# A change to a kernel

A Trainium2 kernel in Tile. Each change is traced through the code before it is run; then its result is given, and at the end why.

## The inputs

From the reference program:

~~~python
D_MODEL = 2048
BATCH = 1
SEQ = 256
DEPTH = 1
GRID_W = 64
CTX_LEN = 256
HEAD_DIM = 128
F_GROUPS = 4
F_W = F_GROUPS * HEAD_DIM
NA_HEADS = 8
NA_W = NA_HEADS * HEAD_DIM
NA_KH = 8
NA_KW = 16
C_GROUPS = 4
C_W = C_GROUPS * HEAD_DIM
CHUNK = 128
D_FF = 5632
CONV_W = 3
EPS = 1e-6
NEG_INF = -1e30
OFF_F = 0
OFF_Q = OFF_F + F_W
OFF_K = OFF_Q + NA_W
OFF_V = OFF_K + NA_W
OFF_C = OFF_V + NA_W
OFF_GATE = OFF_C + 2 * C_W
IN_W = OFF_GATE + 3 * D_MODEL
kernel_name = "hybrid_fourier_natten_gmlp_dit_block"
_first_inputs = setup_inputs
_narrow_inputs = setup_inputs
~~~

## The kernel

This version passes the check below.

~~~python
from contextlib import ExitStack
import concourse.bass as bass
import concourse.tile as tile
from concourse import mybir
from concourse._compat import with_exitstack
from concourse.masks import make_identity
F32 = mybir.dt.float32
F32R = mybir.dt.float32r
AF = mybir.ActivationFunctionType
ALU = mybir.AluOpType
AX = mybir.AxisListType
PSUM = bass.MemoryType.PSUM
P = 128
D = 2048
KT = D // P
T = 256
NT = T // P
NH = 8
FF = 5632
FT = FF // P
CH = [11, 11, 11, 11]
DN_SPLIT = [6, 5]
NB = D // 512
EPS = 1e-6
KH = 6
SCALE = float(P) ** -0.5
@with_exitstack
def block_kernel(ctx: ExitStack, tc: tile.TileContext, a: dict):
    nc = tc.nc
    act, dve, pe = nc.scalar, nc.vector, nc.tensor
    const = ctx.enter_context(tc.tile_pool(name="const", bufs=1))
    rawp = ctx.enter_context(tc.tile_pool(name="rawp", bufs=3))
    spl = ctx.enter_context(tc.tile_pool(name="spl", bufs=3))
    tmp = ctx.enter_context(tc.tile_pool(name="tmp", bufs=9))
    small = ctx.enter_context(tc.tile_pool(name="small", bufs=4))
    ps = ctx.enter_context(tc.tile_pool(name="ps", bufs=8, space=PSUM))
    def psum():
        return ps.tile([P, 512], F32, name="ps_t", tag="ps")
    def t2k():
        return tmp.tile([P, 512], F32, name="t2k", tag="t2k")
    def t1k():
        return tmp.tile([P, T], F32, name="t1k", tag="t1k", bufs=4)
    def load_raw(ap):
        n = ap.shape[-1]
        r = rawp.tile([P, 4096], F32, name="raw", tag="raw")
        nc.sync.dma_start(r[:, :n], ap)
        return r
    def split(src, hi, lo):
        act.copy(hi, src)
        dve.tensor_tensor(lo, src, hi.bitcast(F32), op=ALU.subtract)
    def split_w(src, n):
        hi = spl.tile([P, 1024], F32R, name="whi", tag="whi")
        lo = spl.tile([P, 1024], F32R, name="wlo", tag="wlo")
        split(src, hi[:, :n], lo[:, :n])
        return hi, lo
    def mm3(out, l_hi, l_lo, r_hi, r_lo, start, stop):
        pe.matmul(out, l_hi, r_hi, start=start, stop=False)
        pe.matmul(out, l_hi, r_lo, start=False, stop=False)
        pe.matmul(out, l_lo, r_hi, start=False, stop=stop)
    ident = const.tile([P, P], F32, name="ident")
    make_identity(nc, ident)
    ones = const.tile([P, P], F32, name="ones")
    nc.gpsimd.memset(ones, 1.0)
    eps = const.tile([P, 1], F32, name="eps")
    nc.gpsimd.memset(eps, EPS)
    def load_const(name, shape):
        t = const.tile(shape, F32, name=name + "_sb")
        nc.gpsimd.dma_start(t, a[name])
        return t
    cc = load_const("cc", [P, KT, 2])
    sel = load_const("sel", [4, 2])
    adab = load_const("adab", [P, 4, KT, 2])
    nw = load_const("nw", [P, 2, KT, 2])
    convs = load_const("convs", [P, FT, 4])
    bst = load_const("bst", [P, 4])
    sc = const.tile([P, KT, 2], F32, name="sc")
    act.activation(sc, cc, AF.Silu)
    cst = const.tile([P, KT, 4], F32R, name="cst")
    act.copy(cst[:, :, 0:2], sc)
    dve.tensor_tensor(cst[:, :, 2:4], sc, cst[:, :, 0:2].bitcast(F32), op=ALU.subtract)
    rb_pool = ctx.enter_context(tc.tile_pool(name="rb", bufs=1, side="left"))
    rb_hi = rb_pool.tile([P, KT, T], F32R, name="rb_hi")
    rb_lo = rb_pool.tile([P, KT, T], F32R, name="rb_lo")
    ra_stack = ExitStack()
    ra_pool = ra_stack.enter_context(tc.tile_pool(name="ra", bufs=1, side="right"))
    ra_hi = ra_pool.tile([P, KT, T], F32R, name="ra_hi")
    ra_lo = ra_pool.tile([P, KT, T], F32R, name="ra_lo")
    x_stack = ExitStack()
    xp = x_stack.enter_context(tc.tile_pool(name="xp", bufs=1))
    xs = xp.tile([P, KT, 512], F32, name="xs")
    for i in range(4):
        nc.sync.dma_start(xs[:, 4 * i:4 * i + 4, :], a["xct"][:, 4 * i:4 * i + 4, :])
    ssq = psum()
    for k in range(KT):
        sq = t2k()
        act.activation(sq, xs[:, k, :], AF.Square)
        pe.matmul(ssq, ones, sq, start=(k == 0), stop=(k == KT - 1))
    rstd_x = xp.tile([P, 512], F32, name="rstd_x")
    act.activation(rstd_x, ssq, AF.Sqrt, bias=eps, scale=1.0 / D)
    dve.reciprocal(rstd_x, rstd_x)
    kps = [psum() for _ in range(KH)]
    wk_raw = None
    for g in range(8):
        pm = psum()
        for half in range(2):
            raw = load_raw(a["ada_e"][g, half])
            for c in range(4):
                hi, lo = split_w(raw[:, c * 1024:(c + 1) * 1024], 1024)
                for j in range(2):
                    kk = half * 8 + c * 2 + j
                    pe.matmul(pm[0:4], cst[:, kk, :], hi[:, j * 512:(j + 1) * 512], start=(kk == 0), stop=False)
                    pe.matmul(pm[0:4], cst[:, kk, :], lo[:, j * 512:(j + 1) * 512], start=False, stop=(kk == KT - 1))
        rows = t2k()
        act.copy(rows[0:4], pm[0:4])
        pc = psum()
        for j in range(4):
            pe.matmul(pc[:, 2 * j:2 * j + 2], rows[0:4, j * P:(j + 1) * P], sel, start=True, stop=True)
        mod = small.tile([P, 8], F32, name="mod", tag="mod")
        dve.tensor_tensor(mod[:, 0:4], pc[:, 0:4], adab[:, 0, 2 * g:2 * g + 2, :].rearrange("p k b -> p (k b)"), op=ALU.add)
        dve.tensor_tensor(mod[:, 4:8], pc[:, 4:8], adab[:, 1, 2 * g:2 * g + 2, :].rearrange("p k b -> p (k b)"), op=ALU.add)
        dve.scalar_tensor_tensor(mod[:, 4:8], mod[:, 4:8], 1.0, nw[:, 0, 2 * g:2 * g + 2, :].rearrange("p k b -> p (k b)"),
                                 op0=ALU.add, op1=ALU.mult)
        if g % 2 == 0:
            wk_raw = load_raw(a["wk6"][g // 2])
        for j in range(2):
            k = 2 * g + j
            xn = t2k()
            dve.tensor_tensor(xn, xs[:, k, :], rstd_x, op=ALU.mult)
            h = t2k()
            for s, (r_hi, r_lo) in enumerate(((ra_hi, ra_lo), (rb_hi, rb_lo))):
                act.activation(h[:, s * T:(s + 1) * T], xn[:, s * T:(s + 1) * T], AF.Identity,
                               bias=mod[:, 2 * j + s:2 * j + s + 1], scale=mod[:, 4 + 2 * j + s:5 + 2 * j + s])
                split(h[:, s * T:(s + 1) * T], r_hi[:, k, :], r_lo[:, k, :])
            q4 = (g % 2) * 2 + j
            hi, lo = split_w(wk_raw[:, q4 * KH * P:(q4 + 1) * KH * P], KH * P)
            for h_ in range(KH):
                for s, (r_hi, r_lo) in enumerate(((ra_hi, ra_lo), (rb_hi, rb_lo))):
                    out = kps[h_][:, s * T:(s + 1) * T]
                    st = (k == 0 and s == 0)
                    en = (k == KT - 1 and s == 1)
                    w_hi = hi[:, h_ * P:(h_ + 1) * P]
                    w_lo = lo[:, h_ * P:(h_ + 1) * P]
                    pe.matmul(out, w_hi, r_hi[:, k, :], start=st, stop=False, skip_group_check=True)
                    pe.matmul(out, w_hi, r_lo[:, k, :], start=False, stop=False, skip_group_check=True)
                    pe.matmul(out, w_lo, r_hi[:, k, :], start=False, stop=en, skip_group_check=True)
    x_stack.close()
    att_stack = ExitStack()
    attp = att_stack.enter_context(tc.tile_pool(name="attp", bufs=1, side="left"))
    kT = attp.tile([P, NH, 512], F32, name="kT")
    v = attp.tile([P, 4, NH * P], F32, name="v")
    for h_ in range(KH):
        act.copy(kT[:, h_, :], kps[h_])
    streams = ((ra_hi, ra_lo), (rb_hi, rb_lo))
    def proj_b(ap, ncol, strs, evac):
        nt = ncol // P
        raw = load_raw(ap)
        outs = [[psum() for _ in strs] for _ in range(nt)]
        step = 1024 // ncol
        for c in range(KT // step):
            hi, lo = split_w(raw[:, c * 1024:(c + 1) * 1024], 1024)
            for kk in range(step):
                k = c * step + kk
                for j in range(nt):
                    o = kk * ncol + j * P
                    for s, (r_hi, r_lo) in enumerate(strs):
                        mm3(outs[j][s][:, 0:T], hi[:, o:o + P], lo[:, o:o + P], r_hi[:, k, :], r_lo[:, k, :],
                            k == 0, k == KT - 1)
        for j in range(nt):
            for s in range(len(strs)):
                evac(j, s, outs[j][s])
    def proj_a(aps, nk, lhs, ntt, evac):
        outs = [psum() for _ in range(ntt)]
        total = sum(nk)
        k = 0
        for ap, n in zip(aps, nk):
            raw = load_raw(ap)
            for c in range(0, n, 2):
                m = min(2, n - c)
                hi, lo = split_w(raw[:, c * 512:(c + m) * 512], m * 512)
                for kk in range(m):
                    for t in range(ntt):
                        l_hi, l_lo = lhs(k, t)
                        mm3(outs[t], l_hi, l_lo, hi[:, kk * 512:(kk + 1) * 512], lo[:, kk * 512:(kk + 1) * 512],
                            k == 0, k == total - 1)
                    k += 1
        for t in range(ntt):
            evac(t, outs[t])
    def lhs_of(hi, lo):
        return lambda k, t: (hi[:, k, t * P:(t + 1) * P], lo[:, k, t * P:(t + 1) * P])
    lhs_h = lhs_of(ra_hi, ra_lo)
    lhs_hc = lhs_of(rb_hi, rb_lo)
    def lhs_all(k, t):
        return lhs_h(k, t) if t < NT else lhs_hc(k, t - NT)
    def ev_k(j, s, o):
        act.copy(kT[:, KH + j, s * T:(s + 1) * T], o[:, 0:T])
    proj_b(a["wk2"], 2 * P, streams, ev_k)
    for nb in range(2):
        def ev_v(t, o, nb=nb):
            act.copy(v[:, t, nb * 512:(nb + 1) * 512], o)
        proj_a([a["wv"][nb, 0], a["wv"][nb, 1]], [8, 8], lhs_all, 4, ev_v)
    def ada_sum(blk, width=512):
        acc = tmp.tile([P, 512], F32, name="acc", tag="acc", bufs=2)
        for half in range(2):
            raw = load_raw(a["ada_l"][blk, half])
            for kk in range(8):
                k = half * 8 + kk
                w = raw[:, kk * 512:(kk + 1) * 512]
                if k == 0:
                    dve.tensor_scalar(acc, w, sc[:, k, 0:1], None, op0=ALU.mult)
                else:
                    dve.scalar_tensor_tensor(acc, w, sc[:, k, 0:1], acc, op0=ALU.mult, op1=ALU.add)
        return acc
    def ada_row(dst, blk, brow):
        acc = ada_sum(blk)
        br = t2k()[0:1]
        nc.gpsimd.dma_start(br, a["adab_rows"][brow])
        o = psum()
        pe.matmul(o, ones, acc, start=True, stop=False)
        pe.matmul(o, ones[0:1, :], br, start=False, stop=True)
        act.copy(dst, o)
    mod2 = const.tile([P, 2, KT], F32, name="mod2")
    def ada_col(which, blk, b):
        acc = ada_sum(blk)
        o = psum()
        for j in range(4):
            pe.matmul(o[:, j:j + 1], acc[:, j * P:(j + 1) * P], ones[:, 0:1], start=True, stop=True)
        dst = mod2[:, which, 4 * b:4 * b + 4]
        dve.tensor_tensor(dst, o[:, 0:4], adab[:, 2 + which, 4 * b:4 * b + 4, 0], op=ALU.add)
        if which == 1:
            dve.scalar_tensor_tensor(dst, dst, 1.0, nw[:, 1, 4 * b:4 * b + 4, 0], op0=ALU.add, op1=ALU.mult)
    qT = None
    for h_ in range(NH):
        if h_ % 2 == 0:
            qT = attp.tile([P, 2, T], F32, name="qT", tag="qT", bufs=2)
            def ev_q(j, s, o, qT=qT):
                act.activation(qT[:, j, :], o[:, 0:T], AF.Copy, scale=SCALE)
            proj_b(a["wq"][h_ // 2], 2 * P, streams[0:1], ev_q)
        pT = [t2k() for _ in range(NT)]
        for t in range(NT):
            bias = t1k()
            nc.sync.dma_start(bias, a["bias"][h_, t])
            s_ = psum()
            pe.matmul(s_, qT[:, h_ % 2, t * P:(t + 1) * P], kT[:, h_, :], start=True, stop=True)
            dve.tensor_tensor(s_[:, 0:T], s_[:, 0:T], bias, op=ALU.add)
            nmax = small.tile([P, 1], F32, name="nmax", tag="nmax")
            dve.reduce_max(nmax, s_, axis=AX.X, negate=True)
            e = t2k()
            den = small.tile([P, 1], F32, name="den", tag="den")
            act.activation(e, s_, AF.Exp, bias=nmax, scale=1.0, accum_out=den)
            dve.reciprocal(den, den)
            dve.tensor_scalar(e, e, den, None, op0=ALU.mult)
            tp = psum()
            for j in range(4):
                pe.transpose(tp[:, j * P:(j + 1) * P], e[:, j * P:(j + 1) * P], ident)
            dve.tensor_copy(pT[t], tp)
        o = psum()
        for t in range(NT):
            for j in range(4):
                pe.matmul(o[:, t * P:(t + 1) * P], v[:, j, h_ * P:(h_ + 1) * P], pT[t][:, j * P:(j + 1) * P],
                          start=(j == 0), stop=(j == 3))
        split(o[:, 0:T], rb_hi[:, 4 + h_, :], rb_lo[:, 4 + h_, :])
    dft_n = []
    for t in range(NT):
        w = t2k()
        nc.sync.dma_start(w, a["dft_n"][t])
        dft_n.append(w)
    w = t2k()
    nc.sync.dma_start(w[:, 0:2 * P], a["dft_h"])
    dft_h = w[:, 0:2 * P].rearrange("p (a b) -> p a b", a=2)
    f_sb = [None, None]
    def ev_f(t, o):
        f_sb[t] = t2k()
        act.copy(f_sb[t], o)
    proj_a([a["wf"][0], a["wf"][1]], [8, 8], lhs_h, NT, ev_f)
    for g in range(4):
        o = psum()
        for t in range(NT):
            pe.matmul(o, f_sb[t][:, g * P:(g + 1) * P], dft_n[t], start=(t == 0), stop=(t == NT - 1))
        ab = t2k()
        act.copy(ab, o)
        y = psum()
        pe.matmul(y[:, 0:T], dft_h[:, 0, :], ab[:, 0:T], start=True, stop=False)
        pe.matmul(y[:, 0:T], dft_h[:, 1, :], ab[:, T:2 * T], start=False, stop=True)
        split(y[:, 0:T], rb_hi[:, g, :], rb_lo[:, g, :])
    gnw = t2k()
    nc.sync.dma_start(gnw, a["gnw"])
    w = t2k()
    nc.sync.dma_start(w, a["wst"])
    wst = w.rearrange("p (g i) -> p g i", g=4)
    u = [None, None]
    vz = [None, None]
    def ev_u(t, o):
        u[t] = t2k()
        act.activation(u[t], o, AF.Gelu)
    def ev_vz(t, o):
        vz[t] = t2k()
        act.activation(vz[t], o, AF.Gelu)
    proj_a([a["wz"][1, 0], a["wz"][1, 1]], [8, 8], lhs_h, NT, ev_vz)
    proj_a([a["wz"][0, 0], a["wz"][0, 1]], [8, 8], lhs_h, NT, ev_u)
    for t in range(NT):
        st = small.tile([P, 4, 6], F32, name="st", tag="st")
        ag = small.tile([P, 4, 2], F32, name="ag", tag="ag")
        sd = small.tile([P, 4], F32, name="sd", tag="sd")
        for g in range(4):
            dve.bn_stats(st[:, g, :], vz[t][:, g * P:(g + 1) * P])
            dve.bn_aggr(ag[:, g, :], st[:, g, :])
        act.activation(sd, ag[:, :, 1], AF.Sqrt, bias=eps, scale=1.0)
        dve.reciprocal(sd, sd)
        for g in range(4):
            dve.tensor_scalar(vz[t][:, g * P:(g + 1) * P], vz[t][:, g * P:(g + 1) * P], ag[:, g, 0:1], sd[:, g:g + 1],
                              op0=ALU.subtract, op1=ALU.mult)
        dve.tensor_tensor(vz[t], vz[t], gnw, op=ALU.mult)
        sp = psum()
        for g in range(4):
            pe.matmul(sp[:, g * P:(g + 1) * P], wst[:, g, :], vz[t][:, g * P:(g + 1) * P], start=True, stop=True)
        for g in range(4):
            dve.scalar_tensor_tensor(u[t][:, g * P:(g + 1) * P], sp[:, g * P:(g + 1) * P], bst[:, g:g + 1],
                                     u[t][:, g * P:(g + 1) * P], op0=ALU.add, op1=ALU.mult)
        tp = psum()
        for g in range(4):
            pe.transpose(tp[:, g * P:(g + 1) * P], u[t][:, g * P:(g + 1) * P], ident)
        split(tp.rearrange("p (g t) -> p g t", g=4), rb_hi[:, 12:16, t * P:(t + 1) * P], rb_lo[:, 12:16, t * P:(t + 1) * P])
    att_stack.close()
    g1_stack = ExitStack()
    g1p = g1_stack.enter_context(tc.tile_pool(name="g1p", bufs=1, side="left"))
    g1 = g1p.tile([P, D], F32, name="g1")
    m_stack = ExitStack()
    mp = m_stack.enter_context(tc.tile_pool(name="mp", bufs=1, side="left"))
    m_hi = mp.tile([P, KT, T], F32R, name="m_hi")
    m_lo = mp.tile([P, KT, T], F32R, name="m_lo")
    lhs_b = lhs_of(rb_hi, rb_lo)
    for nb in range(NB):
        gate = {}
        for br in range(3):
            def ev_g(t, o, br=br):
                gate[br, t] = t2k()
                act.activation(gate[br, t], o, AF.Sigmoid)
            proj_a([a["wg"][nb, br, 0], a["wg"][nb, br, 1]], [8, 8], lhs_h, NT, ev_g)
            base, n, ap = ((0, 4, a["wbr"][nb, 0][:, 0:2048]), (4, 8, a["wbr"][nb, 1]),
                           (12, 4, a["wbr"][nb, 0][:, 2048:4096]))[br]
            def ev_b(t, o, br=br):
                dve.tensor_tensor(gate[br, t], gate[br, t], o, op=ALU.mult)
                if br > 0:
                    dve.tensor_tensor(gate[0, t], gate[0, t], gate[br, t], op=ALU.add)
            proj_a([ap], [n], lambda k, t, base=base: lhs_b(base + k, t), NT, ev_b)
        for t in range(NT):
            tp = psum()
            for j in range(4):
                pe.transpose(tp[:, j * P:(j + 1) * P], gate[0, t][:, j * P:(j + 1) * P], ident)
            split(tp.rearrange("p (g t) -> p g t", g=4), m_hi[:, 4 * nb:4 * nb + 4, t * P:(t + 1) * P],
                  m_lo[:, 4 * nb:4 * nb + 4, t * P:(t + 1) * P])
        ada_row(g1[:, nb * 512:(nb + 1) * 512], nb, nb)
        ada_col(0, 4 + nb, nb)
        ada_col(1, 8 + nb, nb)
    ra_stack.close()
    fp = ctx.enter_context(tc.tile_pool(name="fp", bufs=1, side="right"))
    x2 = fp.tile([P, NT, D], F32, name="x2")
    nc.sync.dma_start(x2, a["x_tok"])
    ss2 = fp.tile([P, NT, NB], F32, name="ss2")
    lhs_m = lhs_of(m_hi, m_lo)
    for nb in range(NB):
        def ev_o(t, o, nb=nb):
            cs = slice(nb * 512, (nb + 1) * 512)
            w = t2k()
            dve.tensor_tensor(w, o, g1[:, cs], op=ALU.mult)
            dve.tensor_tensor(x2[:, t, cs], x2[:, t, cs], w, op=ALU.add)
            act.activation(w, x2[:, t, cs], AF.Square, accum_out=ss2[:, t, nb:nb + 1])
        proj_a([a["wo"][nb, 0], a["wo"][nb, 1]], [8, 8], lhs_m, NT, ev_o)
    m_stack.close()
    g1_stack.close()
    def rstd_of(parts):
        r = small.tile([P, 1], F32, name="rstd", tag="rstd")
        dve.reduce_sum(r, parts, axis=AX.X)
        act.activation(r, r, AF.Sqrt, bias=eps, scale=1.0 / D)
        dve.reciprocal(r, r)
        return r
    rs = [rstd_of(ss2[:, t, :]) for t in range(NT)]
    for b in range(NB):
        xn = [t2k() for _ in range(NT)]
        for t in range(NT):
            dve.tensor_scalar(xn[t], x2[:, t, b * 512:(b + 1) * 512], rs[t], None, op0=ALU.mult)
        for jj in range(2):
            tp = psum()
            for j in range(2):
                for t in range(NT):
                    pe.transpose(tp[:, j * T + t * P:j * T + (t + 1) * P],
                                 xn[t][:, (2 * jj + j) * P:(2 * jj + j + 1) * P], ident)
            for j in range(2):
                k = 4 * b + 2 * jj + j
                h2 = t1k()
                dve.tensor_scalar(h2, tp[:, j * T:(j + 1) * T], mod2[:, 1, k:k + 1], mod2[:, 0, k:k + 1],
                                  op0=ALU.mult, op1=ALU.add)
                split(h2, rb_hi[:, k, :], rb_lo[:, k, :])
    g2 = fp.tile([P, D], F32, name="g2")
    hidp = ctx.enter_context(tc.tile_pool(name="hidp", bufs=2, side="left"))
    def up(c):
        n = CH[c]
        h_hi = hidp.tile([P, n, T], F32R, name="hid_hi", tag="hid_hi")
        h_lo = hidp.tile([P, n, T], F32R, name="hid_lo", tag="hid_lo")
        for i in range(n):
            ft = sum(CH[:c]) + i
            raw = load_raw(a["wup"][ft])
            outs = [psum(), psum()]
            for q in range(4):
                hi, lo = split_w(raw[:, q * 1024:(q + 1) * 1024], 1024)
                for kk in range(4):
                    k = 4 * q + kk
                    for j in range(2):
                        o = kk * 256 + j * P
                        mm3(outs[j][:, 0:T], hi[:, o:o + P], lo[:, o:o + P], rb_hi[:, k, :], rb_lo[:, k, :],
                            k == 0, k == KT - 1)
            pa, pg = outs
            y = t1k()
            act.activation(y, pa[:, 0:T], AF.Identity, bias=convs[:, ft, 3:4], scale=convs[:, ft, 1:2])
            dve.scalar_tensor_tensor(y[:, 1:T], pa[:, 0:T - 1], convs[:, ft, 0:1], y[:, 1:T], op0=ALU.mult, op1=ALU.add)
            dve.scalar_tensor_tensor(y[:, 0:T - 1], pa[:, 1:T], convs[:, ft, 2:3], y[:, 0:T - 1], op0=ALU.mult, op1=ALU.add)
            act.activation(y, y, AF.Silu)
            dve.tensor_tensor(y, y, pg[:, 0:T], op=ALU.mult)
            split(y, h_hi[:, i, :], h_lo[:, i, :])
        return h_hi, h_lo
    fin = fp.tile([P, NT, NB], F32, name="fin")
    def down(c, hid):
        n = CH[c]
        last = c == len(CH) - 1
        lhs = lhs_of(*hid)
        for nb in range(NB):
            def ev_d(t, o, nb=nb):
                cs = slice(nb * 512, (nb + 1) * 512)
                w = t2k()
                dve.tensor_tensor(w, o, g2[:, cs], op=ALU.mult)
                dve.tensor_tensor(x2[:, t, cs], x2[:, t, cs], w, op=ALU.add)
                if last:
                    act.activation(w, x2[:, t, cs], AF.Square, accum_out=fin[:, t, nb:nb + 1])
            ap = a["wdn"][c, nb]
            s0 = DN_SPLIT[0] * 512
            proj_a([ap[:, 0:s0], ap[:, s0:]], DN_SPLIT, lhs, NT, ev_d)
    hid = up(0)
    for nb in range(NB):
        ada_row(g2[:, nb * 512:(nb + 1) * 512], 12 + nb, 4 + nb)
    for c in range(len(CH)):
        nxt = up(c + 1) if c + 1 < len(CH) else None
        down(c, hid)
        hid = nxt
    fnw = rawp.tile([P, 4096], F32, name="raw", tag="raw")
    nc.sync.dma_start(fnw[:, 0:D], a["fnw"])
    rf = [rstd_of(fin[:, t, :]) for t in range(NT)]
    for t in range(NT):
        for nb in range(NB):
            cs = slice(nb * 512, (nb + 1) * 512)
            o = t2k()
            dve.scalar_tensor_tensor(o, x2[:, t, cs], rf[t], fnw[:, cs], op0=ALU.mult, op1=ALU.mult)
            nc.sync.dma_start(a["out"][t * P:(t + 1) * P, cs], o)
def _host_layout(inp):
    import numpy as np
    f32 = np.float32
    A = {}
    g = {k: np.asarray(v) for k, v in inp.items()}
    def chan(w, n=KT):
        return w.reshape(n, P).T
    def kblk(w):
        K = w.shape[0] // P
        return w.reshape(K, P, -1).transpose(1, 0, 2).reshape(P, -1)
    x, ctx = g["x"][0], g["ctx"][0]
    xt = x.T.reshape(KT, P, T).transpose(1, 0, 2)
    ct = ctx.T.reshape(KT, P, T).transpose(1, 0, 2)
    A["xct"] = np.concatenate([xt, ct], axis=2)
    A["x_tok"] = x.reshape(NT, P, D).transpose(1, 0, 2)
    A["cc"] = np.stack([chan(g["c"][0]), chan(g["c_ctx"])], axis=2)
    A["sel"] = np.array([[1, 0], [0, 1], [1, 0], [0, 1]], f32)
    ab = g["ada_b"][0].reshape(6, D)
    A["adab"] = np.stack([np.stack([chan(ab[i])] * 2, axis=2) for i in (0, 1, 3, 4)], axis=1)
    A["adab_rows"] = np.concatenate([ab[2].reshape(NB, 1, 512), ab[5].reshape(NB, 1, 512)], axis=0)
    A["nw"] = np.stack([np.stack([chan(w)] * 2, axis=2) for w in (g["norm1_w"][0], g["norm2_w"][0])], axis=1)
    cw, cb = g["ffn_conv_w"][0], g["ffn_conv_b"][0]
    A["convs"] = np.stack([chan(cw[0], FT), chan(cw[1], FT), chan(cw[2], FT), chan(cb, FT)], axis=2)
    A["bst"] = g["gmlp_bs"][0].T
    A["wst"] = g["gmlp_ws"][0].transpose(2, 0, 1).reshape(P, 512)
    A["gnw"] = np.broadcast_to(g["gmlp_norm_w"][0], (P, 512))
    A["fnw"] = np.broadcast_to(g["final_norm_w"], (P, D))
    n = np.arange(T)
    an = 2 * np.pi * ((n[:, None] * n[None, :]) % T) / T
    dn = np.concatenate([np.cos(an), np.sin(an)], axis=1) * float(T) ** -0.5
    A["dft_n"] = dn.astype(f32).reshape(NT, P, 512)
    n = np.arange(P)
    ah = 2 * np.pi * ((n[:, None] * n[None, :]) % P) / P
    A["dft_h"] = np.stack([np.cos(ah), -np.sin(ah)], axis=1).astype(np.float64) * float(P) ** -0.5
    A["dft_h"] = A["dft_h"].astype(f32).reshape(P, 2 * P)
    rpb = g["na_rpb"][0]
    col = np.arange(64)
    cs = np.clip(col - 8, 0, 48)
    inside = (col[None, :] >= cs[:, None]) & (col[None, :] < cs[:, None] + 16)
    dc = np.clip(col[None, :] - col[:, None] + 15, 0, 30)
    r = np.arange(4)
    dr = r[None, :] - r[:, None] + 7
    b = rpb[:, dr[:, None, :, None], dc[None, :, None, :]]
    b = np.where(inside[None, None, :, None, :], b, f32(-1e30))
    A["bias"] = b.reshape(NH, NT, P, T)
    w = g["ada_w"][0]
    e = np.stack([w[:, 0:D].reshape(D, 8, 256), w[:, D:2 * D].reshape(D, 8, 256)], axis=2)
    A["ada_e"] = e.reshape(2, 8, P, 8, 512).transpose(3, 0, 2, 1, 4).reshape(8, 2, P, 4096)
    def cols512(w):
        nb = w.shape[1] // 512
        return w.reshape(2, 8, P, nb, 512).transpose(3, 0, 2, 1, 4).reshape(nb, 2, P, 4096)
    A["ada_l"] = cols512(np.concatenate([w[:, 2 * D:3 * D], w[:, 3 * D:6 * D]], axis=1))
    w = g["w_in"][0]
    wk = w[:, 1536:2560]
    A["wk6"] = wk[:, :KH * P].reshape(4, 4, P, KH * P).transpose(0, 2, 1, 3).reshape(4, P, 4 * KH * P)
    A["wk2"] = kblk(wk[:, KH * P:])
    A["wv"] = cols512(w[:, 2560:3584])
    A["wq"] = np.stack([kblk(w[:, 512 + 256 * i:768 + 256 * i]) for i in range(4)])
    A["wf"] = cols512(w[:, 0:512])[0]
    A["wz"] = cols512(w[:, 3584:4608])
    A["wg"] = cols512(w[:, 4608:]).reshape(3, NB, 2, P, 4096).transpose(1, 0, 2, 3, 4)
    wf, wn, wc = g["w_f_out"][0], g["w_na_out"][0], g["w_c_out"][0]
    A["wbr"] = np.stack([np.stack([kblk(np.concatenate([wf[:, s], wc[:, s]], axis=0)), kblk(wn[:, s])])
                         for s in (slice(i * 512, (i + 1) * 512) for i in range(NB))])
    A["wo"] = cols512(g["w_o"][0])
    w = g["ffn_up"][0].reshape(D, 2, FT, P)
    A["wup"] = w.reshape(KT, P, 2, FT, P).transpose(3, 1, 0, 2, 4).reshape(FT, P, 4096)
    w = g["ffn_down"][0]
    n = CH[0]
    A["wdn"] = w.reshape(len(CH), n, P, NB, 512).transpose(0, 3, 2, 1, 4).reshape(len(CH), NB, P, n * 512)
    return {k: np.ascontiguousarray(v, dtype=f32) for k, v in A.items()}
def kernel(**inputs):
    import concourse.bacc as _bacc
    from concourse.bass_utils import run_bass_kernel_spmd as _run
    arrays = _host_layout(inputs)
    nc = _bacc.Bacc("TRN2", target_bir_lowering=False, num_devices=1)
    aps, feed = {}, {}
    for name, arr in arrays.items():
        feed[f"in_{name}"] = arr
        aps[name] = nc.dram_tensor(f"in_{name}", arr.shape, F32, kind="ExternalInput").ap()
    aps["out"] = nc.dram_tensor("out_dram", (T, D), F32, kind="ExternalOutput").ap()
    with tile.TileContext(nc) as tc:
        block_kernel(tc, aps)
    r = _run(nc, [feed], core_ids=[0])
    return r.results[0]["out_dram"].reshape(1, T, D)
~~~

## The check

Each version is built for the chip and then run in the instruction-level simulator with its race detector on. The run must end, and the outputs must be finite and agree with the reference within bounds. A version can fail by a data race, a semaphore race, a deadlock, NaN or inf, wrong values, a read of memory that it has not written, or a refusal by the build. The simulator fills memory that was never written with NaN and refuses most reads of bytes that still belong to an earlier tile. Tile gives a tile its slot at its first write; tiles of one tag take their slots in the order in which the code first writes them, while other ready work may be reordered; a deadlock over slots is found when the kernel is built.

## Change 1, to the kernel above

~~~diff
--- before.py
+++ after.py
@@ -18,20 +18,26 @@
 NH = 8
 FF = 5632
 FT = FF // P
-CH = [11, 11, 11, 11]
-DN_SPLIT = [6, 5]
+CH = [12, 12, 10, 10]
+RAWN = 3072
+NRAW = 336
 NB = D // 512
 EPS = 1e-6
 KH = 6
+RAW_BUFS = 3
+WK_BUFS = 3
+T2K = 9
+HID_BUFS = 15
+AHEAD = 3
 SCALE = float(P) ** -0.5
 @with_exitstack
 def block_kernel(ctx: ExitStack, tc: tile.TileContext, a: dict):
     nc = tc.nc
     act, dve, pe = nc.scalar, nc.vector, nc.tensor
     const = ctx.enter_context(tc.tile_pool(name="const", bufs=1))
-    rawp = ctx.enter_context(tc.tile_pool(name="rawp", bufs=3))
+    rawp = ctx.enter_context(tc.tile_pool(name="rawp", bufs=RAW_BUFS))
     spl = ctx.enter_context(tc.tile_pool(name="spl", bufs=3))
-    tmp = ctx.enter_context(tc.tile_pool(name="tmp", bufs=9))
+    tmp = ctx.enter_context(tc.tile_pool(name="tmp", bufs=T2K))
     small = ctx.enter_context(tc.tile_pool(name="small", bufs=4))
     ps = ctx.enter_context(tc.tile_pool(name="ps", bufs=8, space=PSUM))
     def psum():
@@ -40,11 +46,18 @@
         return tmp.tile([P, 512], F32, name="t2k", tag="t2k")
     def t1k():
         return tmp.tile([P, T], F32, name="t1k", tag="t1k", bufs=4)
-    def load_raw(ap):
-        n = ap.shape[-1]
-        r = rawp.tile([P, 4096], F32, name="raw", tag="raw")
-        nc.sync.dma_start(r[:, :n], ap)
-        return r
+    stream = a["stream"]
+    cur = {"raw": None, "n": 0, "off": RAWN}
+    def chunk(n, *key):
+        if cur["off"] + n > RAWN:
+            cur["raw"] = rawp.tile([P, RAWN], F32, name="raw", tag="raw")
+            nc.sync.dma_start(cur["raw"], a["w"][cur["n"]])
+            cur["n"] += 1
+            cur["off"] = 0
+        o = cur["off"]
+        cur["off"] += n
+        stream.append((cur["n"] - 1, o, n) + key)
+        return cur["raw"][:, o:o + n]
     def split(src, hi, lo):
         act.copy(hi, src)
         dve.tensor_tensor(lo, src, hi.bitcast(F32), op=ALU.subtract)
@@ -98,43 +111,42 @@
     rstd_x = xp.tile([P, 512], F32, name="rstd_x")
     act.activation(rstd_x, ssq, AF.Sqrt, bias=eps, scale=1.0 / D)
     dve.reciprocal(rstd_x, rstd_x)
+    wkp = x_stack.enter_context(tc.tile_pool(name="wkp", bufs=WK_BUFS))
     kps = [psum() for _ in range(KH)]
-    wk_raw = None
+    halves = ((ra_hi, ra_lo), (rb_hi, rb_lo))
     for g in range(8):
         pm = psum()
-        for half in range(2):
-            raw = load_raw(a["ada_e"][g, half])
-            for c in range(4):
-                hi, lo = split_w(raw[:, c * 1024:(c + 1) * 1024], 1024)
-                for j in range(2):
-                    kk = half * 8 + c * 2 + j
-                    pe.matmul(pm[0:4], cst[:, kk, :], hi[:, j * 512:(j + 1) * 512], start=(kk == 0), stop=False)
-                    pe.matmul(pm[0:4], cst[:, kk, :], lo[:, j * 512:(j + 1) * 512], start=False, stop=(kk == KT - 1))
+        for c in range(8):
+            hi, lo = split_w(chunk(1024, "ada_e", g, c), 1024)
+            for j in range(2):
+                kk = c * 2 + j
+                pe.matmul(pm[0:4], cst[:, kk, :], hi[:, j * 512:(j + 1) * 512], start=(kk == 0), stop=False)
+                pe.matmul(pm[0:4], cst[:, kk, :], lo[:, j * 512:(j + 1) * 512], start=False, stop=(kk == KT - 1))
         rows = t2k()
         act.copy(rows[0:4], pm[0:4])
         pc = psum()
         for j in range(4):
             pe.matmul(pc[:, 2 * j:2 * j + 2], rows[0:4, j * P:(j + 1) * P], sel, start=True, stop=True)
         mod = small.tile([P, 8], F32, name="mod", tag="mod")
-        dve.tensor_tensor(mod[:, 0:4], pc[:, 0:4], adab[:, 0, 2 * g:2 * g + 2, :].rearrange("p k b -> p (k b)"), op=ALU.add)
-        dve.tensor_tensor(mod[:, 4:8], pc[:, 4:8], adab[:, 1, 2 * g:2 * g + 2, :].rearrange("p k b -> p (k b)"), op=ALU.add)
-        dve.scalar_tensor_tensor(mod[:, 4:8], mod[:, 4:8], 1.0, nw[:, 0, 2 * g:2 * g + 2, :].rearrange("p k b -> p (k b)"),
+        ks = slice(2 * g, 2 * g + 2)
+        dve.tensor_tensor(mod[:, 0:4], pc[:, 0:4], adab[:, 0, ks, :].rearrange("p k b -> p (k b)"), op=ALU.add)
+        dve.tensor_tensor(mod[:, 4:8], pc[:, 4:8], adab[:, 1, ks, :].rearrange("p k b -> p (k b)"), op=ALU.add)
+        dve.scalar_tensor_tensor(mod[:, 4:8], mod[:, 4:8], 1.0, nw[:, 0, ks, :].rearrange("p k b -> p (k b)"),
                                  op0=ALU.add, op1=ALU.mult)
-        if g % 2 == 0:
-            wk_raw = load_raw(a["wk6"][g // 2])
         for j in range(2):
             k = 2 * g + j
             xn = t2k()
             dve.tensor_tensor(xn, xs[:, k, :], rstd_x, op=ALU.mult)
             h = t2k()
-            for s, (r_hi, r_lo) in enumerate(((ra_hi, ra_lo), (rb_hi, rb_lo))):
+            for s, (r_hi, r_lo) in enumerate(halves):
                 act.activation(h[:, s * T:(s + 1) * T], xn[:, s * T:(s + 1) * T], AF.Identity,
                                bias=mod[:, 2 * j + s:2 * j + s + 1], scale=mod[:, 4 + 2 * j + s:5 + 2 * j + s])
                 split(h[:, s * T:(s + 1) * T], r_hi[:, k, :], r_lo[:, k, :])
-            q4 = (g % 2) * 2 + j
-            hi, lo = split_w(wk_raw[:, q4 * KH * P:(q4 + 1) * KH * P], KH * P)
+            hi = wkp.tile([P, KH * P], F32R, name="wk_hi", tag="wk_hi")
+            lo = wkp.tile([P, KH * P], F32R, name="wk_lo", tag="wk_lo")
+            split(chunk(KH * P, "wk6", k), hi, lo)
             for h_ in range(KH):
-                for s, (r_hi, r_lo) in enumerate(((ra_hi, ra_lo), (rb_hi, rb_lo))):
+                for s, (r_hi, r_lo) in enumerate(halves):
                     out = kps[h_][:, s * T:(s + 1) * T]
                     st = (k == 0 and s == 0)
                     en = (k == KT - 1 and s == 1)
@@ -150,14 +162,36 @@
     v = attp.tile([P, 4, NH * P], F32, name="v")
     for h_ in range(KH):
         act.copy(kT[:, h_, :], kps[h_])
+    dft_n = attp.tile([P, NT, 512], F32, name="dft_n")
+    nc.gpsimd.dma_start(dft_n, a["dft_n"])
+    dft_h = attp.tile([P, 2, P], F32, name="dft_h")
+    nc.gpsimd.dma_start(dft_h, a["dft_h"])
+    gnw = attp.tile([P, 512], F32, name="gnw")
+    nc.gpsimd.dma_start(gnw, a["gnw"])
+    wst = attp.tile([P, 4, P], F32, name="wst")
+    nc.gpsimd.dma_start(wst, a["wst"])
     streams = ((ra_hi, ra_lo), (rb_hi, rb_lo))
-    def proj_b(ap, ncol, strs, evac):
+    bg = {"jobs": [], "every": 2, "count": 0}
+    def weights(n, *key):
+        hi, lo = split_w(chunk(n, *key), n)
+        bg["count"] += 1
+        if bg["jobs"] and bg["count"] % bg["every"] == 0:
+            try:
+                next(bg["jobs"][0])
+            except StopIteration:
+                bg["jobs"].pop(0)
+        return hi, lo
+    def finish_bg():
+        for job in bg["jobs"]:
+            for _ in job:
+                pass
+        bg["jobs"] = []
+    def proj_b(key, ncol, strs, evac):
         nt = ncol // P
-        raw = load_raw(ap)
         outs = [[psum() for _ in strs] for _ in range(nt)]
         step = 1024 // ncol
         for c in range(KT // step):
-            hi, lo = split_w(raw[:, c * 1024:(c + 1) * 1024], 1024)
+            hi, lo = weights(1024, *key, c)
             for kk in range(step):
                 k = c * step + kk
                 for j in range(nt):
@@ -168,21 +202,16 @@
         for j in range(nt):
             for s in range(len(strs)):
                 evac(j, s, outs[j][s])
-    def proj_a(aps, nk, lhs, ntt, evac):
+    def proj_a(key, nk, lhs, ntt, evac):
         outs = [psum() for _ in range(ntt)]
-        total = sum(nk)
-        k = 0
-        for ap, n in zip(aps, nk):
-            raw = load_raw(ap)
-            for c in range(0, n, 2):
-                m = min(2, n - c)
-                hi, lo = split_w(raw[:, c * 512:(c + m) * 512], m * 512)
-                for kk in range(m):
-                    for t in range(ntt):
-                        l_hi, l_lo = lhs(k, t)
-                        mm3(outs[t], l_hi, l_lo, hi[:, kk * 512:(kk + 1) * 512], lo[:, kk * 512:(kk + 1) * 512],
-                            k == 0, k == total - 1)
-                    k += 1
+        for c in range(nk // 2):
+            hi, lo = weights(1024, *key, c)
+            for kk in range(2):
+                k = 2 * c + kk
+                for t in range(ntt):
+                    l_hi, l_lo = lhs(k, t)
+                    mm3(outs[t], l_hi, l_lo, hi[:, kk * 512:(kk + 1) * 512], lo[:, kk * 512:(kk + 1) * 512],
+                        k == 0, k == nk - 1)
         for t in range(ntt):
             evac(t, outs[t])
     def lhs_of(hi, lo):
@@ -193,34 +222,36 @@
         return lhs_h(k, t) if t < NT else lhs_hc(k, t - NT)
     def ev_k(j, s, o):
         act.copy(kT[:, KH + j, s * T:(s + 1) * T], o[:, 0:T])
-    proj_b(a["wk2"], 2 * P, streams, ev_k)
-    for nb in range(2):
-        def ev_v(t, o, nb=nb):
-            act.copy(v[:, t, nb * 512:(nb + 1) * 512], o)
-        proj_a([a["wv"][nb, 0], a["wv"][nb, 1]], [8, 8], lhs_all, 4, ev_v)
-    def ada_sum(blk, width=512):
+    def ada_sum(blk):
         acc = tmp.tile([P, 512], F32, name="acc", tag="acc", bufs=2)
-        for half in range(2):
-            raw = load_raw(a["ada_l"][blk, half])
-            for kk in range(8):
-                k = half * 8 + kk
-                w = raw[:, kk * 512:(kk + 1) * 512]
+        for c in range(8):
+            w = chunk(1024, "ada_l", blk, c)
+            for kk in range(2):
+                k = c * 2 + kk
                 if k == 0:
-                    dve.tensor_scalar(acc, w, sc[:, k, 0:1], None, op0=ALU.mult)
+                    dve.tensor_scalar(acc, w[:, 0:512], sc[:, 0, 0:1], None, op0=ALU.mult)
                 else:
-                    dve.scalar_tensor_tensor(acc, w, sc[:, k, 0:1], acc, op0=ALU.mult, op1=ALU.add)
-        return acc
+                    dve.scalar_tensor_tensor(acc, w[:, kk * 512:(kk + 1) * 512], sc[:, k, 0:1], acc,
+                                             op0=ALU.mult, op1=ALU.add)
+            if c < 7:
+                yield None
+        yield acc
     def ada_row(dst, blk, brow):
-        acc = ada_sum(blk)
+        for acc in ada_sum(blk):
+            if acc is None:
+                yield
         br = t2k()[0:1]
         nc.gpsimd.dma_start(br, a["adab_rows"][brow])
         o = psum()
         pe.matmul(o, ones, acc, start=True, stop=False)
         pe.matmul(o, ones[0:1, :], br, start=False, stop=True)
-        act.copy(dst, o)
+        act.copy(dst(), o)
+        yield
     mod2 = const.tile([P, 2, KT], F32, name="mod2")
     def ada_col(which, blk, b):
-        acc = ada_sum(blk)
+        for acc in ada_sum(blk):
+            if acc is None:
+                yield
         o = psum()
         for j in range(4):
             pe.matmul(o[:, j:j + 1], acc[:, j * P:(j + 1) * P], ones[:, 0:1], start=True, stop=True)
@@ -228,13 +259,26 @@
         dve.tensor_tensor(dst, o[:, 0:4], adab[:, 2 + which, 4 * b:4 * b + 4, 0], op=ALU.add)
         if which == 1:
             dve.scalar_tensor_tensor(dst, dst, 1.0, nw[:, 1, 4 * b:4 * b + 4, 0], op0=ALU.add, op1=ALU.mult)
+        yield
+    gt = {}
+    for b in range(NB):
+        bg["jobs"].append(ada_col(0, 4 + b, b))
+    for b in range(NB):
+        bg["jobs"].append(ada_col(1, 8 + b, b))
+    for b in range(NB):
+        bg["jobs"].append(ada_row(lambda b=b: gt["g1"][:, b * 512:(b + 1) * 512], b, b))
+    proj_b(("wk2",), 2 * P, streams, ev_k)
+    for nb in range(2):
+        def ev_v(t, o, nb=nb):
+            act.copy(v[:, t, nb * 512:(nb + 1) * 512], o)
+        proj_a(("wv", nb), KT, lhs_all, 4, ev_v)
     qT = None
     for h_ in range(NH):
         if h_ % 2 == 0:
             qT = attp.tile([P, 2, T], F32, name="qT", tag="qT", bufs=2)
             def ev_q(j, s, o, qT=qT):
                 act.activation(qT[:, j, :], o[:, 0:T], AF.Copy, scale=SCALE)
-            proj_b(a["wq"][h_ // 2], 2 * P, streams[0:1], ev_q)
+            proj_b(("wq", h_ // 2), 2 * P, streams[0:1], ev_q)
         pT = [t2k() for _ in range(NT)]
         for t in range(NT):
             bias = t1k()
@@ -259,34 +303,21 @@
                 pe.matmul(o[:, t * P:(t + 1) * P], v[:, j, h_ * P:(h_ + 1) * P], pT[t][:, j * P:(j + 1) * P],
                           start=(j == 0), stop=(j == 3))
         split(o[:, 0:T], rb_hi[:, 4 + h_, :], rb_lo[:, 4 + h_, :])
-    dft_n = []
-    for t in range(NT):
-        w = t2k()
-        nc.sync.dma_start(w, a["dft_n"][t])
-        dft_n.append(w)
-    w = t2k()
-    nc.sync.dma_start(w[:, 0:2 * P], a["dft_h"])
-    dft_h = w[:, 0:2 * P].rearrange("p (a b) -> p a b", a=2)
     f_sb = [None, None]
     def ev_f(t, o):
         f_sb[t] = t2k()
         act.copy(f_sb[t], o)
-    proj_a([a["wf"][0], a["wf"][1]], [8, 8], lhs_h, NT, ev_f)
+    proj_a(("wf",), KT, lhs_h, NT, ev_f)
     for g in range(4):
         o = psum()
         for t in range(NT):
-            pe.matmul(o, f_sb[t][:, g * P:(g + 1) * P], dft_n[t], start=(t == 0), stop=(t == NT - 1))
+            pe.matmul(o, f_sb[t][:, g * P:(g + 1) * P], dft_n[:, t, :], start=(t == 0), stop=(t == NT - 1))
         ab = t2k()
         act.copy(ab, o)
         y = psum()
         pe.matmul(y[:, 0:T], dft_h[:, 0, :], ab[:, 0:T], start=True, stop=False)
         pe.matmul(y[:, 0:T], dft_h[:, 1, :], ab[:, T:2 * T], start=False, stop=True)
         split(y[:, 0:T], rb_hi[:, g, :], rb_lo[:, g, :])
-    gnw = t2k()
-    nc.sync.dma_start(gnw, a["gnw"])
-    w = t2k()
-    nc.sync.dma_start(w, a["wst"])
-    wst = w.rearrange("p (g i) -> p g i", g=4)
     u = [None, None]
     vz = [None, None]
     def ev_u(t, o):
@@ -295,8 +326,8 @@
     def ev_vz(t, o):
         vz[t] = t2k()
         act.activation(vz[t], o, AF.Gelu)
-    proj_a([a["wz"][1, 0], a["wz"][1, 1]], [8, 8], lhs_h, NT, ev_vz)
-    proj_a([a["wz"][0, 0], a["wz"][0, 1]], [8, 8], lhs_h, NT, ev_u)
+    proj_a(("wz", 1), KT, lhs_h, NT, ev_vz)
+    proj_a(("wz", 0), KT, lhs_h, NT, ev_u)
     for t in range(NT):
         st = small.tile([P, 4, 6], F32, name="st", tag="st")
         ag = small.tile([P, 4, 2], F32, name="ag", tag="ag")
@@ -323,7 +354,7 @@
     att_stack.close()
     g1_stack = ExitStack()
     g1p = g1_stack.enter_context(tc.tile_pool(name="g1p", bufs=1, side="left"))
-    g1 = g1p.tile([P, D], F32, name="g1")
+    g1 = gt["g1"] = g1p.tile([P, D], F32, name="g1")
     m_stack = ExitStack()
     mp = m_stack.enter_context(tc.tile_pool(name="mp", bufs=1, side="left"))
     m_hi = mp.tile([P, KT, T], F32R, name="m_hi")
@@ -335,23 +366,19 @@
             def ev_g(t, o, br=br):
                 gate[br, t] = t2k()
                 act.activation(gate[br, t], o, AF.Sigmoid)
-            proj_a([a["wg"][nb, br, 0], a["wg"][nb, br, 1]], [8, 8], lhs_h, NT, ev_g)
-            base, n, ap = ((0, 4, a["wbr"][nb, 0][:, 0:2048]), (4, 8, a["wbr"][nb, 1]),
-                           (12, 4, a["wbr"][nb, 0][:, 2048:4096]))[br]
+            proj_a(("wg", nb, br), KT, lhs_h, NT, ev_g)
+            base, n = ((0, 4), (4, 8), (12, 4))[br]
             def ev_b(t, o, br=br):
                 dve.tensor_tensor(gate[br, t], gate[br, t], o, op=ALU.mult)
                 if br > 0:
                     dve.tensor_tensor(gate[0, t], gate[0, t], gate[br, t], op=ALU.add)
-            proj_a([ap], [n], lambda k, t, base=base: lhs_b(base + k, t), NT, ev_b)
+            proj_a(("wbr", nb, br), n, lambda k, t, base=base: lhs_b(base + k, t), NT, ev_b)
         for t in range(NT):
             tp = psum()
             for j in range(4):
                 pe.transpose(tp[:, j * P:(j + 1) * P], gate[0, t][:, j * P:(j + 1) * P], ident)
             split(tp.rearrange("p (g t) -> p g t", g=4), m_hi[:, 4 * nb:4 * nb + 4, t * P:(t + 1) * P],
                   m_lo[:, 4 * nb:4 * nb + 4, t * P:(t + 1) * P])
-        ada_row(g1[:, nb * 512:(nb + 1) * 512], nb, nb)
-        ada_col(0, 4 + nb, nb)
-        ada_col(1, 8 + nb, nb)
     ra_stack.close()
     fp = ctx.enter_context(tc.tile_pool(name="fp", bufs=1, side="right"))
     x2 = fp.tile([P, NT, D], F32, name="x2")
@@ -365,7 +392,8 @@
             dve.tensor_tensor(w, o, g1[:, cs], op=ALU.mult)
             dve.tensor_tensor(x2[:, t, cs], x2[:, t, cs], w, op=ALU.add)
             act.activation(w, x2[:, t, cs], AF.Square, accum_out=ss2[:, t, nb:nb + 1])
-        proj_a([a["wo"][nb, 0], a["wo"][nb, 1]], [8, 8], lhs_m, NT, ev_o)
+        proj_a(("wo", nb), KT, lhs_m, NT, ev_o)
+    finish_bg()
     m_stack.close()
     g1_stack.close()
     def rstd_of(parts):
@@ -392,17 +420,17 @@
                                   op0=ALU.mult, op1=ALU.add)
                 split(h2, rb_hi[:, k, :], rb_lo[:, k, :])
     g2 = fp.tile([P, D], F32, name="g2")
-    hidp = ctx.enter_context(tc.tile_pool(name="hidp", bufs=2, side="left"))
-    def up(c):
-        n = CH[c]
-        h_hi = hidp.tile([P, n, T], F32R, name="hid_hi", tag="hid_hi")
-        h_lo = hidp.tile([P, n, T], F32R, name="hid_lo", tag="hid_lo")
-        for i in range(n):
+    hidp = ctx.enter_context(tc.tile_pool(name="hidp", bufs=HID_BUFS, side="left"))
+    for b in range(NB):
+        bg["jobs"].append(ada_row(lambda b=b: g2[:, b * 512:(b + 1) * 512], 12 + b, 4 + b))
+    hids = [[] for _ in CH]
+    def up(c, i0, i1):
+        hid = hids[c]
+        for i in range(i0, i1):
             ft = sum(CH[:c]) + i
-            raw = load_raw(a["wup"][ft])
             outs = [psum(), psum()]
             for q in range(4):
-                hi, lo = split_w(raw[:, q * 1024:(q + 1) * 1024], 1024)
+                hi, lo = weights(1024, "wup", ft, q)
                 for kk in range(4):
                     k = 4 * q + kk
                     for j in range(2):
@@ -416,13 +444,16 @@
             dve.scalar_tensor_tensor(y[:, 0:T - 1], pa[:, 1:T], convs[:, ft, 2:3], y[:, 0:T - 1], op0=ALU.mult, op1=ALU.add)
             act.activation(y, y, AF.Silu)
             dve.tensor_tensor(y, y, pg[:, 0:T], op=ALU.mult)
-            split(y, h_hi[:, i, :], h_lo[:, i, :])
-        return h_hi, h_lo
+            h_hi = hidp.tile([P, T], F32R, name="hid_hi", tag="hid_hi")
+            h_lo = hidp.tile([P, T], F32R, name="hid_lo", tag="hid_lo")
+            split(y, h_hi, h_lo)
+            hid.append((h_hi, h_lo))
     fin = fp.tile([P, NT, NB], F32, name="fin")
     def down(c, hid):
         n = CH[c]
         last = c == len(CH) - 1
-        lhs = lhs_of(*hid)
+        def lhs(k, t):
+            return hid[k][0][:, t * P:(t + 1) * P], hid[k][1][:, t * P:(t + 1) * P]
         for nb in range(NB):
             def ev_d(t, o, nb=nb):
                 cs = slice(nb * 512, (nb + 1) * 512)
@@ -431,18 +462,19 @@
                 dve.tensor_tensor(x2[:, t, cs], x2[:, t, cs], w, op=ALU.add)
                 if last:
                     act.activation(w, x2[:, t, cs], AF.Square, accum_out=fin[:, t, nb:nb + 1])
-            ap = a["wdn"][c, nb]
-            s0 = DN_SPLIT[0] * 512
-            proj_a([ap[:, 0:s0], ap[:, s0:]], DN_SPLIT, lhs, NT, ev_d)
-    hid = up(0)
-    for nb in range(NB):
-        ada_row(g2[:, nb * 512:(nb + 1) * 512], 12 + nb, 4 + nb)
+            proj_a(("wdn", sum(CH[:c]), nb), n, lhs, NT, ev_d)
+    bg["every"] = 2
+    up(0, 0, CH[0])
+    finish_bg()
     for c in range(len(CH)):
-        nxt = up(c + 1) if c + 1 < len(CH) else None
-        down(c, hid)
-        hid = nxt
-    fnw = rawp.tile([P, 4096], F32, name="raw", tag="raw")
+        if c + 1 < len(CH):
+            up(c + 1, 0, AHEAD)
+        down(c, hids[c])
+        if c + 1 < len(CH):
+            up(c + 1, AHEAD, CH[c + 1])
+    fnw = rawp.tile([P, RAWN], F32, name="raw", tag="raw")
     nc.sync.dma_start(fnw[:, 0:D], a["fnw"])
+    assert cur["n"] <= NRAW, cur["n"]
     rf = [rstd_of(fin[:, t, :]) for t in range(NT)]
     for t in range(NT):
         for nb in range(NB):
@@ -474,17 +506,16 @@
     cw, cb = g["ffn_conv_w"][0], g["ffn_conv_b"][0]
     A["convs"] = np.stack([chan(cw[0], FT), chan(cw[1], FT), chan(cw[2], FT), chan(cb, FT)], axis=2)
     A["bst"] = g["gmlp_bs"][0].T
-    A["wst"] = g["gmlp_ws"][0].transpose(2, 0, 1).reshape(P, 512)
+    A["wst"] = g["gmlp_ws"][0].transpose(2, 0, 1)
     A["gnw"] = np.broadcast_to(g["gmlp_norm_w"][0], (P, 512))
     A["fnw"] = np.broadcast_to(g["final_norm_w"], (P, D))
     n = np.arange(T)
     an = 2 * np.pi * ((n[:, None] * n[None, :]) % T) / T
     dn = np.concatenate([np.cos(an), np.sin(an)], axis=1) * float(T) ** -0.5
-    A["dft_n"] = dn.astype(f32).reshape(NT, P, 512)
+    A["dft_n"] = dn.astype(f32).reshape(NT, P, 512).transpose(1, 0, 2)
     n = np.arange(P)
     ah = 2 * np.pi * ((n[:, None] * n[None, :]) % P) / P
-    A["dft_h"] = np.stack([np.cos(ah), -np.sin(ah)], axis=1).astype(np.float64) * float(P) ** -0.5
-    A["dft_h"] = A["dft_h"].astype(f32).reshape(P, 2 * P)
+    A["dft_h"] = np.stack([np.cos(ah), -np.sin(ah)], axis=1) * float(P) ** -0.5
     rpb = g["na_rpb"][0]
     col = np.arange(64)
     cs = np.clip(col - 8, 0, 48)
@@ -495,32 +526,48 @@
     b = rpb[:, dr[:, None, :, None], dc[None, :, None, :]]
     b = np.where(inside[None, None, :, None, :], b, f32(-1e30))
     A["bias"] = b.reshape(NH, NT, P, T)
-    w = g["ada_w"][0]
-    e = np.stack([w[:, 0:D].reshape(D, 8, 256), w[:, D:2 * D].reshape(D, 8, 256)], axis=2)
-    A["ada_e"] = e.reshape(2, 8, P, 8, 512).transpose(3, 0, 2, 1, 4).reshape(8, 2, P, 4096)
-    def cols512(w):
-        nb = w.shape[1] // 512
-        return w.reshape(2, 8, P, nb, 512).transpose(3, 0, 2, 1, 4).reshape(nb, 2, P, 4096)
-    A["ada_l"] = cols512(np.concatenate([w[:, 2 * D:3 * D], w[:, 3 * D:6 * D]], axis=1))
-    w = g["w_in"][0]
-    wk = w[:, 1536:2560]
-    A["wk6"] = wk[:, :KH * P].reshape(4, 4, P, KH * P).transpose(0, 2, 1, 3).reshape(4, P, 4 * KH * P)
-    A["wk2"] = kblk(wk[:, KH * P:])
-    A["wv"] = cols512(w[:, 2560:3584])
-    A["wq"] = np.stack([kblk(w[:, 512 + 256 * i:768 + 256 * i]) for i in range(4)])
-    A["wf"] = cols512(w[:, 0:512])[0]
-    A["wz"] = cols512(w[:, 3584:4608])
-    A["wg"] = cols512(w[:, 4608:]).reshape(3, NB, 2, P, 4096).transpose(1, 0, 2, 3, 4)
-    wf, wn, wc = g["w_f_out"][0], g["w_na_out"][0], g["w_c_out"][0]
-    A["wbr"] = np.stack([np.stack([kblk(np.concatenate([wf[:, s], wc[:, s]], axis=0)), kblk(wn[:, s])])
-                         for s in (slice(i * 512, (i + 1) * 512) for i in range(NB))])
-    A["wo"] = cols512(g["w_o"][0])
-    w = g["ffn_up"][0].reshape(D, 2, FT, P)
-    A["wup"] = w.reshape(KT, P, 2, FT, P).transpose(3, 1, 0, 2, 4).reshape(FT, P, 4096)
-    w = g["ffn_down"][0]
-    n = CH[0]
-    A["wdn"] = w.reshape(len(CH), n, P, NB, 512).transpose(0, 3, 2, 1, 4).reshape(len(CH), NB, P, n * 512)
     return {k: np.ascontiguousarray(v, dtype=f32) for k, v in A.items()}
+def _host_stream(inp, stream):
+    import numpy as np
+    g = {k: np.asarray(v) for k, v in inp.items()}
+    ada, w_in, up, down, wo = (g[k][0] for k in ("ada_w", "w_in", "ffn_up", "ffn_down", "w_o"))
+    branch = [g[k][0] for k in ("w_f_out", "w_na_out", "w_c_out")]
+    def take(w, k0, nk, c0, nc_):
+        return w[k0 * P:(k0 + nk) * P, c0:c0 + nc_].reshape(nk, P, nc_).transpose(1, 0, 2)
+    def two(w, k0, nk, c0, c1, nc_):
+        return np.stack([take(w, k0, nk, c0, nc_), take(w, k0, nk, c1, nc_)], axis=2)
+    def piece(name, *i):
+        if name == "ada_e":
+            return two(ada, 2 * i[1], 2, 256 * i[0], D + 256 * i[0], 256)
+        if name == "ada_l":
+            return take(ada, 2 * i[1], 2, 2 * D + 512 * i[0], 512)
+        if name == "wk6":
+            return take(w_in, i[0], 1, 1536, KH * P)
+        if name == "wk2":
+            return take(w_in, 4 * i[0], 4, 1536 + KH * P, 256)
+        if name == "wq":
+            return take(w_in, 4 * i[1], 4, 512 + 256 * i[0], 256)
+        if name == "wv":
+            return take(w_in, 2 * i[1], 2, 2560 + 512 * i[0], 512)
+        if name == "wf":
+            return take(w_in, 2 * i[0], 2, 0, 512)
+        if name == "wz":
+            return take(w_in, 2 * i[1], 2, 3584 + 512 * i[0], 512)
+        if name == "wg":
+            return take(w_in, 2 * i[2], 2, 4608 + D * i[1] + 512 * i[0], 512)
+        if name == "wbr":
+            return take(branch[i[1]], 2 * i[2], 2, 512 * i[0], 512)
+        if name == "wo":
+            return take(wo, 2 * i[1], 2, 512 * i[0], 512)
+        if name == "wup":
+            return two(up, 4 * i[1], 4, P * i[0], FF + P * i[0], P)
+        if name == "wdn":
+            return take(down, i[0] + 2 * i[2], 2, 512 * i[1], 512)
+        raise KeyError(name)
+    w = np.zeros((NRAW, P, RAWN), np.float32)
+    for raw, off, n, *key in stream:
+        w[raw, :, off:off + n] = piece(*key).reshape(P, n)
+    return w
 def kernel(**inputs):
     import concourse.bacc as _bacc
     from concourse.bass_utils import run_bass_kernel_spmd as _run
@@ -531,7 +578,10 @@
         feed[f"in_{name}"] = arr
         aps[name] = nc.dram_tensor(f"in_{name}", arr.shape, F32, kind="ExternalInput").ap()
     aps["out"] = nc.dram_tensor("out_dram", (T, D), F32, kind="ExternalOutput").ap()
+    aps["w"] = nc.dram_tensor("in_w", (NRAW, P, RAWN), F32, kind="ExternalInput").ap()
+    aps["stream"] = []
     with tile.TileContext(nc) as tc:
         block_kernel(tc, aps)
+    feed["in_w"] = _host_stream(inputs, aps["stream"])
     r = _run(nc, [feed], core_ids=[0])
     return r.results[0]["out_dram"].reshape(1, T, D)
~~~

### Trace

1. The diff in order.
   - Constants: `CH = [12, 12, 10, 10]`, `RAWN = 3072`, `NRAW = 336`, and `HID_BUFS` and `AHEAD`.
   - `chunk` replaces `load_raw`. Tag `raw` becomes 3 slots of 12 KiB fed from `a["w"]`, and `stream` records each piece.
   - Phase 1: `ada_e` is read through `chunk`, and a new pool `wkp` holds `wk_hi`/`wk_lo`.
   - `attp` gains `dft_n`, `dft_h`, `gnw` and `wst`.
   - `weights` advances a background generator on every second call. `proj_a` and `proj_b` take keys.
   - `ada_sum`, `ada_row` and `ada_col` become generators. g1 is written through `gt["g1"]`.
   - `hidp` holds one 1 KiB tile per FF block in 15 slots per tag. `up` takes a range.
   - Host: `_host_stream` builds `w` after tracing.

2. Space in phase 1 is tight, so bytes per partition with 32 B padding:
   - raw 36864, spl 24576, tmp 18432+4096+4096 = 26624, small about 1152, const about 3232.
   - rb and ra 65536, xp 34816, wkp 3·2·3072 = 18432.
   - Sum 211232. The Trainium skill (SBUF) gives about 208 KiB usable, which is about 212,800. It fits by about 1,600 B.
   - This assumes `make_identity` takes no lasting space. No printed line shows that it does.

3. Space later. Without xp and wkp the base is 157984. `attp` holds 16384+16384+4096+1024+2048+2048+4096 = 46080, giving 204064. The gate phase adds 40960, giving 198944. The FFN has 125216 + about 24640 + 30720 = 180576. All are below about 212,800.

4. Does `chunk` overrun its tile or the array? The test `cur["off"] + n > RAWN` opens a new tile.
   - g=0: eight 1024s take 3+3+2, offset 2048. The first 768 reaches 2816 and the second opens tile 4.
   - g=1 starts at 768: two fit, then 3 and 3, then a new tile with two 768s, offset 1536. Three tiles.
   - g=2: one fits, then 3, 3, 1, then two 768s reach 2560. Three tiles.
   - g=3 repeats g=0. The eight groups use 4+3+3+4+3+3+4+3 = 27 tiles and end at 1536.
   - Afterwards every piece is 1024. Weights 220+176+88 = 484, background 16·8 = 128, total 612. One fits, and 611 more need 204 tiles. 27+204 = 231, below 336, so the assert holds.

5. Are all read bytes of a raw tile written? The DMA fills all 3072 columns from `w`, which starts as zeros. The feed is built after tracing but before `_run`, so the data is present.

6. Host pieces against consumers.
   - `ada_e`: `two(ada, 2c, 2, 256g, D+256g, 256)` gives [P,2,2,256], shift then scale per k, as `hi[:, j*512...]` expects.
   - `wup` gives [P,4,2,128], and `o = kk * 256 + j * P` picks value and gate.
   - `wq` and `wk2` give [P,4,256] at columns 512+256i and 2304.
   - `wg` uses 4608 + 2048·br + 512·nb, the old order. `wbr` has 2, 4 and 2 pieces matching n = 4, 8, 4.
   - `ada_l` starts at 2D, like the old concatenation. `wdn` starts at block `sum(CH[:c])`: 0, 12, 24, 34; the last piece of c=3 is blocks 42 and 43.
   - `wst`, `dft_n` and `dft_h` have the shapes of their new tiles. The layouts agree.

7. Could a background row touch `gt["g1"]` before it exists? A job takes 8 working `next` calls and a ninth that pops it.
   - Eight column jobs use 72 advances. The first row copies at advance 80, which is weights call 160.
   - Calls before g1 is made: 4 (`wk2`) + 16 (`wv`) + 16 (`wq`) + 8 (`wf`) + 16 (`wz`) = 60. `dst()` is evaluated late, so the name exists.

8. Is each g1 quarter traced before its read? Rows copy at advances 80, 89, 98, 107, that is calls 160, 178, 196, 214. Gates end at 60+128 = 188. `ev_o` for nb = 0..3 follows calls 196, 204, 212, 220. The closest is nb=3: written during call 214, read after 220. The last pop is at call 216, so the first `finish_bg` finds nothing left. `mod2` columns are complete by call 144, before the norm that reads them.

9. g2: `up(0, 0, 12)` makes 48 calls, hence 24 advances. `finish_bg()` drains the rest before `down(0)`. A partly used generator continues inside `for _ in job`. All four quarters precede the first `g2[:, cs]` read.

10. Does `acc` survive the generator? `for acc in ada_sum(blk)` leaves the last yielded tile bound, and no value overwrites it. The first weight uses `tensor_scalar`, which writes acc before any accumulation. Only one job is active, against 2 slots.

11. Could slots form a cycle?
    - PSUM: phase 1 holds 6 `kps` plus `pm` and `pc`, exactly 8. Later at most 4 outs plus one background tile.
    - `t2k`: gates hold 4 and `br` one, against 9; `u` and `vz` hold 4, and the DFT tables no longer take any.
    - `whi`/`wlo`: the background calls no `split_w`. A raw view is consumed before code returns to an earlier tile.
    - `wk_hi`: three slots, one live at a time in code.

12. hidp: 12 tiles of c=0 plus 3 ahead is 15, exactly the count. `down(0)` frees 12, then `up(1, 3, 12)` takes 9. c=1 then has 12 plus 3 ahead, again 15. Then 10+3 = 13. Every slot wait points to reads earlier in the code.

13. Accumulation: `proj_a` with n=12 or 10 covers k=0..n-1 in pairs, with start at 0 and stop at n-1. A background matmul between them writes a separate PSUM tile, so by the Trainium skill (PSUM) its start flag clears bits of another bank only.

14. Operands: `split` now receives whole tiles (`hi` of wkp, `h_hi`) and calls `hi.bitcast(F32)`. Previously it got slices. The code already calls `rearrange` on whole tiles, but no line shows `bitcast` on one. A small doubt stays, with no contrary line. The new GpSimd DMAs write SBUF in matching dtype. `fnw[:, 0:D]` fits 3072 columns.

15. Pool closing: `att_stack.close()` and `ra_stack.close()` occur with jobs pending, yet those jobs use only `sc`, `adab`, `nw`, `mod2`, tmp, raw, PSUM and g1. g1 closes after `finish_bg()`.

16. Weighing: no fault followed from any step. The riskiest new access is the background write of g1, closed by `gt["g1"]` at call 60 against 160 and by call 214 against the read after 220. Residual risks are the margin of about 1,600 B and the whole-tile `bitcast`. The forecast is a pass.

Verdict before the run: it passes the check (chance of passing: 85 in 100).

### Result

The version passed the check.

## Why change 1 passed

A near version deadlocked:

~~~text
DeadlockException: Deadlock detected!
Tile hid_hi_9266 (needed by I-9268, InstTensorCopy from kernel.py::61) is waiting for a slot of tag 'hid_hi' (without tag= or offset=, a tile's tag is its name) of pool 'hidp' (bufs=15); all of that tag's slots are held by hid_hi_7259, hid_hi_7391, hid_hi_7523, hid_hi_7661, hid_hi_7792, hid_hi_7924, hid_hi_8056, hid_hi_8188, hid_hi_8324, hid_hi_8457, hid_hi_8589, hid_hi_8721, hid_hi_8886, hid_hi_9014, hid_hi_9140.
[cut]
~~~

From that version to this one:

~~~diff
--- before.py
+++ after.py
@@ -29,4 +29,5 @@
 T2K = 9
 HID_BUFS = 15
+AHEAD = 3
 SCALE = float(P) ** -0.5
 @with_exitstack
@@ -423,8 +424,8 @@
     for b in range(NB):
         bg["jobs"].append(ada_row(lambda b=b: g2[:, b * 512:(b + 1) * 512], 12 + b, 4 + b))
-    def up(c):
-        n = CH[c]
-        hid = []
-        for i in range(n):
+    hids = [[] for _ in CH]
+    def up(c, i0, i1):
+        hid = hids[c]
+        for i in range(i0, i1):
             ft = sum(CH[:c]) + i
             outs = [psum(), psum()]
@@ -448,5 +449,4 @@
             split(y, h_hi, h_lo)
             hid.append((h_hi, h_lo))
-        return hid
     fin = fp.tile([P, NT, NB], F32, name="fin")
     def down(c, hid):
@@ -465,10 +465,12 @@
             proj_a(("wdn", sum(CH[:c]), nb), n, lhs, NT, ev_d)
     bg["every"] = 2
-    hid = up(0)
+    up(0, 0, CH[0])
     finish_bg()
     for c in range(len(CH)):
-        nxt = up(c + 1) if c + 1 < len(CH) else None
-        down(c, hid)
-        hid = nxt
+        if c + 1 < len(CH):
+            up(c + 1, 0, AHEAD)
+        down(c, hids[c])
+        if c + 1 < len(CH):
+            up(c + 1, AHEAD, CH[c + 1])
     fnw = rawp.tile([P, RAWN], F32, name="raw", tag="raw")
     nc.sync.dma_start(fnw[:, 0:D], a["fnw"])
~~~

The tightest place is the new `hidp` pool. Each FF block takes one `hid_hi` and one `hid_lo` tile, and each tag has 15 slots. Every block of chunk c must live until `down(c, hids[c])` has read it, because each of its four `nb` passes uses all blocks.

This version writes 12 blocks in `up(0, 0, CH[0])` and then 3 in `up(c + 1, 0, AHEAD)`: exactly 15. `down` follows in the code and ends the life of 12. Only then does `up(c + 1, AHEAD, CH[c + 1])` ask for 9 more. The counts before each later `down` are 15, 13 and 10.

The near version had the same `HID_BUFS = 15` but ran `nxt = up(c + 1)` whole before `down(c, hid)`, which needs 12+12 = 24. Its message lists 15 holders. Recounted, they are likely the 12 of chunk 0 and 3 of chunk 1, with `hid_hi_9266` the fourth block of chunk 1.

The deciding rule is the stated Tile one: tiles of one tag are first written in code order. `down` needs its own later `whi` and PSUM slots, so it likely could not be moved ahead of the blocked `up` work; the message does not show that chain. Splitting `up` at `AHEAD` is what prevents the deadlock. It is found while building, so nothing reaches a chip.

The trace in hindsight. The forecast was right. Step 12 decided it: "12 tiles of c=0 plus 3 ahead is 15, exactly the count", then 9 after `down(0)`, 15 again, and 13, all of which recount correctly. One list is incomplete: step 15 says the pending jobs use "only" the things it names, but `ada_row` and `ada_col` also read `ones`. That tile is in `const`, which stays open, so the conclusion of the step holds. Step 16 ranked the background write of g1 as the riskiest access, whereas the near run points to `hidp`; step 12 had already closed that place.

Two doubts are settled for this build and simulator: the unprinted inside of `make_identity` in step 2, where 211232 of about 212,800 bytes still fit, and `bitcast` on a whole tile in step 14.

To carry over. When a producer of per-block tiles is run ahead of the consumer of the previous chunk, count the previous chunk's live tiles plus every tile written before that consumer in code order, and compare the sum with the tag's slots at each chunk.
